# A change to a kernel

A Trainium2 kernel in Tile for eight cores. Each change is traced through the code before it is run; then its result is given, and at the end why.

## The inputs

From the reference program:

~~~python
D_MODEL = 1024
BATCH = 1
SEQ = 512
DEPTH = 2
D_FF = ((8 * D_MODEL // 3 + 127) // 128) * 128
FFN_HALF = 0.5
N_SUB = 3
ML_HEADS = 4
ML_QK = D_MODEL // 2
ML_V = D_MODEL
ML_DK = ML_QK // ML_HEADS
ML_DV = ML_V // ML_HEADS
ML_CHUNK = 64
ML_IN = 2 * ML_QK + 2 * ML_V + 2 * ML_HEADS
MB_EXPAND = 2
MB_DI = MB_EXPAND * D_MODEL
MB_HEADDIM = 64
MB_HEADS = MB_DI // MB_HEADDIM
MB_GROUPS = 4
MB_HPG = MB_HEADS // MB_GROUPS
MB_STATE = 128
MB_CONV = 4
MB_CHUNK = 128
MB_CONV_DIM = MB_DI + 2 * MB_GROUPS * MB_STATE
MB_IN = 2 * MB_DI + 2 * MB_GROUPS * MB_STATE + MB_HEADS
N_MLSTM_LAYERS = (DEPTH + 1) // 2
N_MAMBA_LAYERS = DEPTH // 2
EPS = 1e-6
kernel_name = "hybrid_mlstm_mamba2_macaron_adaln"
_drawn_inputs = setup_float32
def setup_float32(seed: int = 0) -> dict:
    key = jax.random.key(0)
    ks = jax.random.split(key, 24)
    D = D_MODEL
    nrm = lambda k, shape, fan_in: jax.random.normal(k, shape, jnp.float32) * (fan_in ** -0.5)
    u_dt = jax.random.uniform(ks[17], (N_MAMBA_LAYERS, MB_HEADS), jnp.float32)
    dt0 = jnp.exp(u_dt * (math.log(0.1) - math.log(1e-3)) + math.log(1e-3))
    ig_b = 0.5 * jax.random.normal(ks[12], (N_MLSTM_LAYERS, ML_HEADS), jnp.float32)
    fg_b = 3.0 + 3.0 * jax.random.uniform(ks[13], (N_MLSTM_LAYERS, ML_HEADS), jnp.float32)
    return {
        "x": jax.random.normal(ks[0], (BATCH, SEQ, D), jnp.float32),
        "c": jax.random.normal(ks[1], (BATCH, D), jnp.float32),
        "ada_w": 0.5 * nrm(ks[2], (DEPTH, D, 3 * N_SUB * D), D),
        "ada_b": 0.02 * jax.random.normal(ks[3], (DEPTH, 3 * N_SUB * D), jnp.float32),
        "norm_pre": 1.0 + 0.1 * jax.random.normal(ks[4], (DEPTH, N_SUB, D), jnp.float32),
        "norm_post": 1.0 + 0.1 * jax.random.normal(ks[5], (DEPTH, N_SUB, D), jnp.float32),
        "ffn_w1": nrm(ks[6], (DEPTH, 2, D, D_FF), D),
        "ffn_w3": nrm(ks[7], (DEPTH, 2, D, D_FF), D),
        "ffn_w2": nrm(ks[8], (DEPTH, 2, D_FF, D), D_FF),
        "ml_w_in": nrm(ks[9], (N_MLSTM_LAYERS, D, ML_IN), D),
        "ml_b_gate": jnp.concatenate([ig_b, fg_b], axis=-1),
        "ml_norm_w": 1.0 + 0.1 * jax.random.normal(ks[10], (N_MLSTM_LAYERS, ML_V), jnp.float32),
        "ml_w_out": nrm(ks[11], (N_MLSTM_LAYERS, ML_V, D), ML_V),
        "mb_w_in": nrm(ks[14], (N_MAMBA_LAYERS, D, MB_IN), D),
        "mb_conv_w": nrm(ks[15], (N_MAMBA_LAYERS, MB_CONV, MB_CONV_DIM), MB_CONV),
        "mb_conv_b": 0.02 * jax.random.normal(ks[16], (N_MAMBA_LAYERS, MB_CONV_DIM), jnp.float32),
        "mb_dt_bias": dt0 + jnp.log(-jnp.expm1(-dt0)),
        "mb_A_log": jnp.log(jax.random.uniform(ks[18], (N_MAMBA_LAYERS, MB_HEADS), jnp.float32, 1.0, 16.0)),
        "mb_D": 1.0 + 0.1 * jax.random.normal(ks[19], (N_MAMBA_LAYERS, MB_HEADS), jnp.float32),
        "mb_norm_w": 1.0 + 0.1 * jax.random.normal(ks[20], (N_MAMBA_LAYERS, MB_DI), jnp.float32),
        "mb_w_out": nrm(ks[21], (N_MAMBA_LAYERS, MB_DI, D), MB_DI),
    }
def setup_float32(seed=0):
    import zlib
    import numpy as np
    out = dict(_drawn_inputs(seed))
    spreads = {}
    factors = {'mb_conv_b': 8.0, 'mb_D': 2.941}
    for name, (base, spread) in spreads.items():
        noise = np.random.default_rng([zlib.crc32(name.encode()), seed]).standard_normal(out[name].shape)
        drawn = base * np.exp(spread * noise) if base else spread * noise
        out[name] = __import__('jax').numpy.asarray(drawn.astype(out[name].dtype))
    for name, factor in factors.items():
        out[name] = (out[name] * factor).astype(out[name].dtype)
    return out
def setup_inputs():
    return {k: jnp.asarray(v).astype(jnp.bfloat16) for k, v in setup_float32(0).items()}
~~~

## The kernel

This version passes the check below. Parts that the changes do not touch are left out, as marked.

~~~python
from concourse import bass, mybir
import concourse.tile as tile
BF = mybir.dt.bfloat16
F32 = mybir.dt.float32
I32 = mybir.dt.int32
AF = mybir.ActivationFunctionType
OP = mybir.AluOpType
AX = mybir.AxisListType
ALL = [list(range(8))]
EPS = 1e-6
EPS_HI = 1.0223388671875e-3
EPS_LO = 1024 * EPS - EPS_HI
NH = 2
TOK = 512 // NH
OWN = TOK // 8
NT = TOK // 128
KF = (128, 128, 96)
# ... lines 18 to 33 left out
class Net:
    def __init__(self, tc, ins, outs, const, work, psum):
        self.tc, self.nc, self.ins, self.out = tc, tc.nc, ins, outs[0]
        self.const, self.work, self.psum = const, work, psum
        self.pid = self.nc.sync.partition_id()
    def sb(self, shape, dt, name, **kw):
        return self.const.tile(shape, dt, name=name, **kw)
    def wk(self, shape, dt, name, tag=None, **kw):
        return self.work.tile(shape, dt, name=name, tag=tag or name, **kw)
    def ps(self, shape, dt=F32, name="mm", tag=None, **kw):
        return self.psum.tile(shape, dt, name=name, tag=tag or name, **kw)
    def gate(self, dmas, inst):
        if inst is None:
            return
        for d in dmas:
            self.tc.add_manual_dep(
                d.ins,
                inst.ins.name,
                mybir.DependencyInfo(mybir.DependencyClass.Sync, mybir.DependencyReason.DATA),
                reason="paced load",
            )
# ... lines 55 to 61 left out
    def sigmoid(self, x, bias80, tag):
        nc = self.nc
        m, n = x.shape[0], x.shape[-1]
        s = self.wk([128, n], F32, tag)
        v = s[0:m, :]
        nc.scalar.activation(v, x, AF.Relu, bias=bias80[0:m, :])
        nc.scalar.activation(v, v, AF.Exp, scale=-1.0, bias=self.c80[0:m, :])
        nc.scalar.activation(v, v, AF.Ln, bias=1.0)
        nc.scalar.activation(v, v, AF.Exp, scale=-1.0)
        return v
    def consts(self):
        nc = self.nc
        self.ident = self.sb([128, 128], BF, "ident")
# ... lines 75 to 84 left out
        self.c80 = self.sb([128, 1], F32, "c80")
# ... lines 86 to 100 left out
    def load_x(self):
        nc, pid = self.nc, self.pid
# ... lines 103 to 106 left out
        pt = self.ps([128, 8, 64], BF, "xT", tag="mm")
# ... lines 108 to 114 left out
    def rows_to_cols(self, srcs, name):
        nc = self.nc
        n = sum(k for _, k in srcs)
        st = self.sb([n, 128], BF, name + "_r")
# ... lines 119 to 122 left out
        pt = self.ps([128, n], BF, name + "_p", tag="mm")
# ... lines 124 to 127 left out
    def load_small(self):
        ins, nc = self.ins, self.nc
# ... lines 130 to 134 left out
    def load_cols(self):
        ins = self.ins
# ... lines 137 to 142 left out
        t = self.sb([128, 3072], BF, f"ada{l}{s}", tag="ada", bufs=2)
        d = self.nc.sync.dma_start(out=t[:], in_=self.ins["ada_w"][l, :, s * 3072:(s + 1) * 3072])
        return t, [d]
    def mods(self, l, s, adaw):
        nc, tc = self.nc, self.tc
        pm = self.ps([128, 24], F32, "pmod", tag="sm")
        for b in range(24):
            nc.tensor.matmul(pm[:, b:b + 1], lhsT=adaw[:, b * 128:(b + 1) * 128], rhs=self.cact[:],
                             start=True, stop=True)
        mp = self.sb([128, 24], F32, f"mp{l}{s}")
        nc.vector.tensor_copy(mp[:], pm[:])
        mg = self.sb([128, 8, 24], F32, f"mg{l}{s}")
        with tc.collective(replica_groups=ALL, shared_outs=[mg[:]], sems=1, stream="m") as cc:
            inc = cc.remote_dma_broadcast_einops(mg[:], mp[:], remote_sem=cc.sems[0], repeat="R p f -> S p R f")
            cc.wait_inc(cc.sems[0], inc, acquire=[mg[:]])
        m = self.sb([128, 24], F32, f"mod{l}{s}")
        self.mod_in = nc.vector.tensor_reduce(m[:], mg[:].rearrange("p r b -> p b r"), axis=AX.X, op=OP.add)
        nc.vector.tensor_add(m[:], m[:], self.adab[l][:, s * 24:(s + 1) * 24])
        i = l * 3 + s
        gp = self.norms[:, i * 8:(i + 1) * 8]
        gq = self.norms[:, 48 + i * 8:48 + (i + 1) * 8]
        P1 = self.sb([128, 8], F32, f"P1{l}{s}")
        G = self.sb([128, 8], F32, f"G{l}{s}")
        nc.vector.scalar_tensor_tensor(P1[:], m[:, 8:16], 1.0, gp, OP.add, OP.mult)
        nc.vector.scalar_tensor_tensor(G[:], m[:, 16:24], 1.0 if s == 1 else 0.5, gq, OP.mult, OP.mult)
        return P1, m, G
    def meansq(self, p, sq, n):
        self.nc.tensor.matmul(p, lhsT=self.meanw[0:2, :], rhs=self.epsr[:, 0:n], start=True, stop=False)
# ... lines 171 to 177 stand in the diff
        sq = self.wk([128, 8, OWN], BF, f"sqx{h}")
        nc.scalar.activation(sq[:], x[:], AF.Square)
# ... lines 180 to 195 stand in the diff
        with tc.collective(replica_groups=ALL, shared_outs=[rec[:]], sems=1, stream=f"h{h}") as cc:
            inc = cc.remote_dma_broadcast_einops(rec[:], part[:], remote_sem=cc.sems[0],
# ... lines 198 to 204 stand in the diff
        y = self.wk([128, 8, OWN], F32, f"y{h}")
        pt = self.ps([128, W + OWN], F32, "ych", tag="ch")
        py = pt[:, 0:W]
        if not scaled:
            slots = [rec[:, r, :] for r in range(8)]
        else:
            rf = rec[:].rearrange("p (g e) f -> p g e f", e=2)
            s8 = self.wk([128, 4, 2 * OWN], F32, f"s8{h}")
            nc.vector.tensor_tensor(s8[:], rf[:, :, 0, W:W + 2 * OWN], rf[:, :, 1, W:W + 2 * OWN], OP.add)
            s4 = self.wk([128, 4, OWN], F32, f"s4{h}")
            nc.vector.tensor_tensor(s4[:], s8[:, :, 0:OWN], s8[:, :, OWN:2 * OWN], OP.add)
            l4 = self.wk([128, 4, OWN], F32, f"l4{h}")
            nc.scalar.activation(l4[:], s4[:], AF.Ln)
            rb = self.wk([128, 4, OWN], BF, f"rb{h}")
            nc.scalar.activation(rb[:], l4[:], AF.Exp, scale=-0.5)
            t4 = self.wk([128, 4, W], BF, f"t4{h}")
            nc.vector.tensor_tensor(t4[:], rf[:, :, 0, 0:W], rf[:, :, 1, 0:W], OP.add)
# ... lines 222 to 258 stand in the diff
        t3 = self.sb([128, 8, 352], BF, f"w3_{l}{w}", tag="w3", bufs=2)
        t2 = self.sb([128, 3, 1024], BF, f"w2_{l}{w}", tag="w2", bufs=2)
        w2 = ins["ffn_w2"][l, w]
        a = [nc.sync.dma_start(out=t1[:], in_=ins["ffn_w1"][l, w].rearrange("(c p) f -> p c f", p=128))]
# ... lines 263 to 289 stand in the diff
        hd = pid // 2
        q = self.sb([128, 8, 128], BF, "ml_q")
        k = self.sb([128, 8, 128], BF, "ml_k")
        v = self.sb([128, 8, 130], BF, "ml_v")
        o = self.sb([128, 8, 128], BF, "ml_o")
        wo = self.sb([128, 1024], BF, "ml_wo")
        gt = self.sb([128, 8, 8], BF, "ml_gt")
        bg = self.sb([128, 2], BF, "ml_bg")
        nw = self.sb([128, 1], BF, "ml_nw")
        ds = [
            nc.sync.dma_start(out=q[:], in_=w[:, :, bass.ds(hd * 128, 128)]),
            nc.sync.dma_start(out=k[:], in_=w[:, :, bass.ds(hd * 128 + 512, 128)]),
            nc.sync.dma_start(out=v[:, :, 0:128], in_=w[:, :, bass.ds(pid * 128 + 1024, 128)]),
            nc.sync.dma_start(out=v[:, :, 128:129], in_=w[:, :, bass.ds(hd + 3072, 1)]),
            nc.sync.dma_start(out=v[:, :, 129:130], in_=w[:, :, bass.ds(hd + 3076, 1)]),
            nc.sync.dma_start(out=o[:], in_=w[:, :, bass.ds(pid * 128 + 2048, 128)]),
            nc.sync.dma_start(out=wo[:], in_=ins["ml_w_out"][0]),
            nc.sync.dma_start(out=bg[:, 0:1], in_=ins["ml_b_gate"][0:1, bass.ds(hd, 1)].to_broadcast([128, 1])),
# ... lines 308 to 333 stand in the diff
            pv = self.ps([128, 130], F32, "pv", tag="mm")
            for c in range(8):
                nc.tensor.matmul(pv[:], lhsT=ha[:, c, (128 // OWN) * j:(128 // OWN) * (j + 1), :].rearrange("p r f -> p (r f)"), rhs=wv[:, c, :], start=(c == 0),
                                 stop=(c == 7))
            v = self.sb([128, 128], BF, f"v{T0 + j}")
# ... lines 339 to 346 stand in the diff
        nc.scalar.activation(ab[:], gat[:, 1, :], AF.Abs)
        nc.scalar.activation(ab[:], ab[:], AF.Exp, scale=-1.0)
        nc.scalar.activation(ab[:], ab[:], AF.Ln, bias=1.0)
        nc.vector.tensor_scalar(mn[:], gat[:, 1, :], 0.0, None, OP.min)
        nc.vector.tensor_tensor(lf[:], mn[:], ab[:], OP.subtract)
        st["lf"].append(lf)
        pF = self.ps([128, NT], F32, "pF", tag="sm")
        for j in range(NT):
            prev = [st["lf"][t // NT][:, t % NT:t % NT + 1] for t in range(T0 + j)]
            for i, l in enumerate(prev):
                nc.tensor.matmul(pF[:, j:j + 1], lhsT=self.onesf[:], rhs=l, start=(i == 0), stop=False)
            nc.tensor.matmul(pF[:, j:j + 1], lhsT=self.trif[:], rhs=lf[:, j:j + 1], start=(len(prev) == 0), stop=True)
        F = self.wk([128, NT], F32, "Fcol")
        nc.vector.tensor_copy(F[:], pF[:])
# ... lines 361 to 371 stand in the diff
        st["M"].append(M)
        em = self.wk([128, TOK], F32, "em")
        nc.vector.tensor_tensor(em[:], prow[:, 1, :], M[:], OP.add)
        nc.scalar.activation(em[:], em[:], AF.Exp, scale=-1.0)
        nc.vector.tensor_scalar(em[:], em[:], 1e15, None, OP.min)
        st["k"].append(k)
        st["v"] += vs
        pn = self.ps([128, TOK], F32, "pn", tag="acc")
        pd = self.ps([128, TOK], F32, "pden", tag="acc")
        S = T0 + NT
        for i in range(S):
# ... lines 383 to 387 left out
            ui = st["u"][i // NT][:, i % NT:i % NT + 1]
            E = self.wk([128, TOK], F32, "E")
            dg = off + (128 if i >= T0 else 0)
            if dg < TOK:
                nc.scalar.activation(E[:, dg:], M[:, dg:], AF.Exp, scale=-1.0, bias=ui)
            if i >= T0:
                ex = self.wk([128, 128], F32, "ex")
                nc.vector.tensor_scalar(ex[:], M[:, off:off + 128], ui, 0.0, OP.subtract, OP.max)
                nc.scalar.activation(E[:, off:off + 128], ex[:], AF.Exp, scale=-1.0)
                nc.vector.tensor_tensor(E[:, off:off + 128], E[:, off:off + 128], self.trif[:], OP.mult)
            P = self.wk([128, TOK], BF, "P")
# ... lines 399 to 412 stand in the diff
        pss = self.ps([128, TOK], F32, "pss", tag="sm")
        gs = []
        for i, (t, g) in enumerate(zip(hs, gates)):
            if g is None:
                gb = self.wk([128, TOK], BF, f"gat{i}")
                nc.vector.tensor_copy(gb[:], t)
                sq = self.wk([128, TOK], BF, "hsq")
                nc.scalar.activation(sq[:], t, AF.Square)
            else:
                sq = self.wk([128, TOK], BF, "hsq")
                nc.scalar.activation(sq[:], t, AF.Square)
                gb = self.wk([128, TOK], BF, f"gat{i}")
                nc.vector.tensor_tensor(gb[:], t, g, OP.mult)
            nc.tensor.matmul(pss[:], lhsT=self.onesb[:], rhs=sq[:], start=(i == 0), stop=(i == len(hs) - 1))
            gs.append(gb[:])
        hi = part[:, :, 8 * OWN:9 * OWN]
        sv = self.wk([128, TOK], F32, "ssv")
        if bias is None:
            nc.vector.tensor_scalar(sv[:], pss[:], scale, 0.5 * EPS, OP.mult, OP.add)
        else:
            nc.vector.scalar_tensor_tensor(sv[:], pss[:], scale, bias[:], OP.mult, OP.add)
# ... lines 434 to 505 stand in the diff
        if h == 0:
            nc.vector.memset(pre[:, :, 0:3], 0.0)
        else:
            nc.vector.tensor_copy(pre[:, :, 0:3], st["pre"][:, :, TOK:TOK + 3])
# ... lines 510 to 516 stand in the diff
                nc.scalar.activation(pre[:, i, 3:], pp[:], AF.Identity)
            pc = self.ps([128, TOK], F32, "pconv", tag="mm")
            for k in range(4):
# ... lines 520 to 531 stand in the diff
        nc.scalar.activation(ab[:], ab[:], AF.Exp, scale=-1.0)
        nc.scalar.activation(ab[:], ab[:], AF.Ln, bias=1.0)
        nc.vector.scalar_tensor_tensor(dt[:], dr[:], 0.0, ab[:], OP.max, OP.add)
        dA = self.wk([128, NT, 4], F32, "dA")
        nc.vector.tensor_tensor(dA[:], dt[:], A[:].unsqueeze(1).to_broadcast([128, NT, 4]), OP.mult)
        pa = self.ps([128, NT + 1, 4], F32, "pa", tag="sm")
# ... lines 538 to 545 left out
        na = self.wk([128, NT, 4], F32, "nacol")
        nc.vector.tensor_scalar(na[:], a[:, 0:NT, :], -1.0, None, OP.mult)
        hi = self.wk([128, NT, 4], BF, "ahi")
# ... lines 549 to 554 stand in the diff
            px = self.ps([128, 3, 128], BF, "px", tag="mm")
            for i in range(3):
                nc.tensor.transpose(px[:, i, :], xc[:, i, j * 128:(j + 1) * 128], self.ident[:])
            nc.vector.tensor_tensor(
                xdt[:, j, :].rearrange("p (h d) -> p h d", h=4), px[:, 0:2, :].rearrange("p c (h d) -> p (c h) d", h=2),
                dt[:, j, :].unsqueeze(2).to_broadcast([128, 4, 64]), OP.mult)
# ... lines 561 to 566 stand in the diff
        pcb = self.ps([128, NB, 128], F32, "pcb", tag="mm")
        b0 = 0
        for i in range(NT):
            n = NT - i
            nc.tensor.matmul(pcb[:, b0:b0 + n, :], lhsT=xc[:, 2, i * 128:(i + 1) * 128], rhs=xc[:, 3, i * 128:TOK],
# ... lines 572 to 577 stand in the diff
            pr = self.ps([128, NB, 128], F32, "prw", tag="mm")
            b = 0
            for i in range(NT):
                for j in range(i, NT):
                    o = pr[:, b, :]
                    nc.tensor.matmul(o, lhsT=hi[:, j, hd:hd + 1].to_broadcast([128, 128]), rhs=self.ident[:], start=True, stop=False)
                    nc.tensor.matmul(o, lhsT=lo[:, j, hd:hd + 1].to_broadcast([128, 128]), rhs=self.ident[:], start=False, stop=(i != j))
                    if i == j:
                        nc.tensor.matmul(o, lhsT=self.ident[:], rhs=self.negm[:], start=False, stop=True)
                    b += 1
            b = 0
            for i in range(NT):
                n = NT - i
                nc.scalar.activation(Wm[:, hd, b:b + n, :], pr[:, b:b + n, :], AF.Exp, bias=na[:, i, hd:hd + 1])
                b += n
            if h:
                pr2 = self.ps([128, TOK], F32, "prw2", tag="mm")
                for j in range(NT):
                    o = pr2[:, j * 128:(j + 1) * 128]
# ... lines 597 to 602 stand in the diff
        ys, gates = [], []
        for c in range(2):
            py = self.ps([128, TOK], F32, "py", tag="acc")
            for e in range(2):
# ... lines 607 to 614 left out
                if h:
                    nc.tensor.matmul(o, lhsT=st["state"][:, hd * 64:(hd + 1) * 64], rhs=cex[:, hd, :], start=False, stop=True)
            y = self.wk([128, TOK], F32, f"ym{c}")
            nc.vector.scalar_tensor_tensor(y[:], xc[:, c, :], Dc[:, c:c + 1], py[:], OP.mult, OP.add)
# ... lines 619 to 624 stand in the diff
            nc.vector.tensor_tensor(ws[:], a[:, NT:NT + 1, :].to_broadcast([128, NT, 4]), a[:, 0:NT, :], OP.subtract)
            nc.scalar.activation(ws[:], ws[:], AF.Exp)
            pst = self.ps([128, 256], F32, "pst", tag="mm")
            for j in range(NT):
                xw = self.wk([128, 4, 64], BF, "xw")
                nc.vector.tensor_tensor(xw[:], xdt[:, j, :].rearrange("p (h d) -> p h d", h=4),
                                        ws[:, j, :].unsqueeze(2).to_broadcast([128, 4, 64]), OP.mult)
                nc.tensor.matmul(pst[:], lhsT=xdt_f[j][:], rhs=xw[:].rearrange("p h d -> p (h d)"), start=(j == 0), stop=(j == NT - 1))
# ... lines 633 to 641 stand in the diff
        with tc.collective(replica_groups=ALL, shared_outs=[xa[:]], sems=1, stream=f"h{h}") as cc:
            inc = cc.remote_dma_broadcast_einops(xa[:], xb[:], remote_sem=cc.sems[0], repeat="R p c f -> S p c R f")
            cc.wait_inc(cc.sems[0], inc, acquire=[xa[:]])
        for j in range(NT):
            o = self.wk([128, 8, 128], BF, "ot")
            pt = self.ps([128, 8, 128], BF, "pot", tag="mm")
            for c in range(8):
                nc.tensor.transpose(pt[:, c, :], xa[:, c, (128 // OWN) * j:(128 // OWN) * (j + 1), :].rearrange("p r f -> p (r f)"), self.ident[:])
            nc.scalar.activation(o[:, 0:4], pt[:, 0:4], AF.Identity)
            nc.vector.tensor_copy(o[:, 4:8], pt[:, 4:8])
            r0 = h * TOK + j * 128
            nc.sync.dma_start(out=self.out[0, r0:r0 + 128, :], in_=o[:].rearrange("p c f -> p (c f)"))
def kernel(tc, ins, outs):
    with tc.tile_pool(name="const", bufs=1) as const, \
            tc.tile_pool(name="work", bufs=1) as work, \
            tc.tile_pool(name="psum", bufs=1, space=bass.MemoryType.PSUM) as psum:
        PS = {"mm": 4, "acc": 2, "sm": 1, "ch": 1}
# ... lines 659 to 664 stand in the diff
        ada, wts, late = {}, {}, {}
        def load(sub, inst):
            ada[sub], a = net.load_ada(*sub)
            if sub[1] == 1:
                wts[sub], b, late[sub] = net.load_ml() if sub[0] == 0 else net.load_mb()
            else:
                wts[sub], b, late[sub] = net.load_ffn(sub[0], sub[1] // 2)
            net.gate(a + b, inst)
        net.load_x()
        load(subs[0], None)
        net.load_cols()
# ... lines 676 to 698 stand in the diff
~~~

## The check

Each version is built for the chip and then run in the instruction-level simulator with its race detector on. The run must end, and the outputs must be finite and agree with the reference within bounds. A version can fail by a data race, a semaphore race, a deadlock, NaN or inf, wrong values, a read of memory that it has not written, or a refusal by the build. The simulator fills memory that was never written with NaN and refuses most reads of bytes that still belong to an earlier tile. Tile gives a tile its slot at its first write; tiles of one tag take their slots in the order in which the code first writes them, while other ready work may be reordered; a deadlock over slots is found when the kernel is built.

## Change 1, to the kernel above

~~~diff
--- before.py
+++ after.py
@@ -171,7 +171,7 @@
         for c in range(8):
             self.nc.tensor.matmul(p, lhsT=self.meanw[:], rhs=sq[:, c, :], start=False, stop=(c == 7))
         return p
-    def pre(self, h, mod, mixer):
+    def pre(self, h, mod, mixer, ha):
         nc, tc = self.nc, self.tc
         P1, m, _ = mod
         x = self.x[h]
@@ -180,16 +180,18 @@
         t = self.wk([128, 8, OWN], F32, f"hx{h}")
         hm = self.wk([128, 8, OWN], BF, f"hm{h}")
         nc.vector.tensor_tensor(t[:], x[:], P1[:].unsqueeze(2).to_broadcast([128, 8, OWN]), OP.mult)
+        yield
         ss = self.ps([128, OWN], F32, "ssx", tag="sm")
         r = self.rsqrt(self.meansq(ss[:], sq, OWN), OWN, f"x{h}")
         nc.vector.tensor_tensor(t[:], t[:], r[:].unsqueeze(1).to_broadcast([128, 8, OWN]), OP.mult)
         nc.vector.tensor_tensor(hm[:], t[:], m[:, 0:8].unsqueeze(2).to_broadcast([128, 8, OWN]), OP.add)
-        ha = self.wk([128, 8, 8, OWN], BF, f"hall{h}")
+        t = self.wk([128, 8, 8, OWN], BF, f"hall{h}")
         pat = "R p c f -> S p c R f" if mixer else "R p c f -> S p R c f"
-        with tc.collective(replica_groups=ALL, shared_outs=[ha[:]], sems=1, stream=f"h{h}") as cc:
-            inc = cc.remote_dma_broadcast_einops(ha[:], hm[:], remote_sem=cc.sems[0], repeat=pat)
-            cc.wait_inc(cc.sems[0], inc, acquire=[ha[:]])
-        return ha
+        with tc.collective(replica_groups=ALL, shared_outs=[t[:]], sems=1, stream=f"h{h}") as cc:
+            inc = cc.remote_dma_broadcast_einops(t[:], hm[:], remote_sem=cc.sems[0], repeat=pat)
+            cc.wait_inc(cc.sems[0], inc, acquire=[t[:]])
+        ha[h] = t
+        yield
     def a2a(self, h, part, width):
         tc = self.tc
         rec = self.wk([128, 8, width], BF, f"rec{h}", tag=f"rec{h}")
@@ -198,7 +200,7 @@
                                                  rearrange="R p S f -> S p R f")
             cc.wait_inc(cc.sems[0], inc, acquire=[rec[:]])
         return rec
-    def post(self, h, rec, mod, scaled):
+    def post(self, h, rec, mod, scaled, hook):
         nc = self.nc
         _, _, G = mod
         W = 8 * OWN
@@ -222,37 +224,46 @@
             t4v = t4[:].rearrange("p g (c f) -> p g c f", c=8)
             nc.vector.tensor_tensor(t4v, t4v, rb[:].unsqueeze(2).to_broadcast([128, 4, 8, OWN]), OP.mult)
             slots = [t4[:, r, :] for r in range(4)]
-        first = None
         for i, v in enumerate(slots):
             m = nc.tensor.matmul(py, lhsT=self.ident[:], rhs=v, start=(i == 0), stop=(i == len(slots) - 1))
-            first = first or m
+            if i == 0 and hook:
+                hook(m)
         sq = self.wk([128, 8, OWN], BF, f"sqy{h}")
         nc.scalar.activation(sq[:], py.rearrange("p (c f) -> p c f", c=8), AF.Square)
         nc.vector.tensor_tensor(y[:], py.rearrange("p (c f) -> p c f", c=8),
                                 G[:].unsqueeze(2).to_broadcast([128, 8, OWN]), OP.mult)
+        yield
         r = self.rsqrt(self.meansq(pt[:, W:W + OWN], sq, OWN), OWN, f"y{h}")
         nc.vector.tensor_tensor(y[:], y[:], r[:].unsqueeze(1).to_broadcast([128, 8, OWN]), OP.mult)
         x = self.x[h]
         nc.vector.tensor_tensor(x[:], x[:], y[:], OP.add)
-        return first
     def down(self, h, srcs, wts, part, W):
         nc = self.nc
-        last = None
         pv = part[:, :, 0:8 * OWN].rearrange("p s (c f) -> p c s f", c=8)
-        per = max(1, 512 // TOK)
-        for d in range(0, 8, per):
-            pd = self.ps([128, per, TOK], F32, "dn", tag="mm")
-            for e in range(per):
-                for k, (s, w) in enumerate(zip(srcs, wts)):
-                    last = nc.tensor.matmul(pd[:, e, :], lhsT=w[:, (d + e) * 128:(d + e + 1) * 128], rhs=s,
-                                            start=(k == 0), stop=(k == len(srcs) - 1))
-            src = pd[:].rearrange("p e (s f) -> p e s f", s=8)
-            for e in range(per):
-                if (d + e) % 4 != 3:
-                    nc.scalar.activation(pv[:, d + e], src[:, e], AF.Identity)
-                else:
-                    nc.vector.tensor_copy(pv[:, d + e], src[:, e])
-        return last
+        pds = [self.ps([128, 2, TOK], F32, "dn", tag="mm") for _ in range(4)]
+        K = len(srcs)
+        def mm(d, e, k):
+            c = 2 * d + e
+            nc.tensor.matmul(pds[d][:, e, :], lhsT=wts[k][:, c * 128:(c + 1) * 128], rhs=srcs[k],
+                             start=(k == 0 and e == 0), stop=(k == K - 1 and e == 1))
+        for d in range(4):
+            for e in range(2):
+                for k in range(K - 1):
+                    mm(d, e, k)
+        if K > 1:
+            yield
+        for d in range(4):
+            for e in range(2):
+                mm(d, e, K - 1)
+            src = pds[d][:].rearrange("p e (s f) -> p e s f", s=8)
+            dst = pv[:, 2 * d:2 * d + 2]
+            if d == 3:
+                nc.scalar.activation(dst[:, 0], src[:, 0], AF.Identity)
+                nc.vector.tensor_copy(dst[:, 1], src[:, 1])
+            elif d == 1:
+                nc.vector.tensor_copy(dst, src)
+            else:
+                nc.scalar.activation(dst, src, AF.Identity)
     def load_ffn(self, l, w):
         nc, ins = self.nc, self.ins
         t1 = self.sb([128, 8, 352], BF, f"w1_{l}{w}", tag="w1", bufs=2)
@@ -263,27 +274,29 @@
         b = [nc.sync.dma_start(out=t3[:], in_=ins["ffn_w3"][l, w].rearrange("(c p) f -> p c f", p=128))]
         b += [nc.sync.dma_start(out=t2[:, 0:2, :], in_=w2[0:256, :].rearrange("(c p) f -> p c f", p=128)),
               nc.sync.dma_start(out=t2[0:96, 2, :], in_=w2[256:352, :])]
-        return (t1, t3, t2), a, b
-    def ffn(self, h, ha, wt):
+        return (lambda: (t1, t3, t2)), a, b
+    def ffn(self, h, ha, wt, out):
         nc = self.nc
         t1, t3, t2 = wt
         gs = []
-        first = None
         for f, m in enumerate(KF):
-            p = self.ps([128, 2, TOK], F32, "up", tag="mm")
+            p = self.ps([128, 2, TOK], F32, "up", tag="mm" if f == 1 else "acc")
             for e, w in enumerate((t1, t3)):
                 for c in range(8):
-                    i = nc.tensor.matmul(p[0:m, e, :], lhsT=w[:, c, f * 128:f * 128 + m], rhs=ha[:, :, c, :],
-                                         start=(c == 0), stop=(c == 7))
-                    first = first or i
-            s = self.sigmoid(p[0:m, 0, :], self.c80, f"sig{f % 2}")
-            g = self.wk([128, TOK], BF, f"g{f}{h}")
-            nc.vector.tensor_tensor(s, s, p[0:m, 0, :], OP.mult)
-            nc.vector.tensor_tensor(g[0:m, :], s, p[0:m, 1, :], OP.mult)
-            gs.append(g[0:m, :])
+                    nc.tensor.matmul(p[0:m, e, :], lhsT=w[:, c, f * 128:f * 128 + m], rhs=ha[:, :, c, :],
+                                     start=(c == 0), stop=(c == 7))
+                if e == 0:
+                    s = self.sigmoid(p[0:m, 0, :], self.c80, f"sig{f % 2}")
+                    nc.vector.tensor_tensor(s, s, p[0:m, 0, :], OP.mult)
+                else:
+                    g = self.wk([128, TOK], BF, f"g{f}{h}")
+                    nc.vector.tensor_tensor(g[0:m, :], s, p[0:m, 1, :], OP.mult)
+                    gs.append(g[0:m, :])
+                yield
         part = self.wk([128, 8, 8 * OWN], BF, f"part{h}", tag=f"part{h}")
-        last = self.down(h, gs, [t2[0:m, k, :] for k, m in enumerate(KF)], part, 8 * OWN)
-        return self.a2a(h, part, 8 * OWN), first, last
+        yield from self.down(h, gs, [t2[0:m, k, :] for k, m in enumerate(KF)], part, 8 * OWN)
+        out[h] = self.a2a(h, part, 8 * OWN)
+        yield
     def load_ml(self):
         nc, ins, pid = self.nc, self.ins, self.pid
         w = ins["ml_w_in"][0].rearrange("(c p) f -> p c f", p=128)
@@ -308,26 +321,30 @@
             nc.sync.dma_start(out=bg[:, 1:2], in_=ins["ml_b_gate"][0:1, bass.ds(hd + 4, 1)].to_broadcast([128, 1])),
             nc.sync.dma_start(out=nw[:], in_=ins["ml_norm_w"][0, :].rearrange("(p o) -> p o", o=1)),
         ]
-        nwf = self.sb([128, 1], F32, "ml_nwf")
-        nc.vector.tensor_copy(nwf[:], nw[:])
         ws = self.sb([128, 1024], BF, "ml_ws")
-        nc.vector.tensor_scalar(ws[:], wo[:], nwf[:], None, OP.mult)
-        return (q, k, v, o, ws, bg), ds[0:2], ds[2:]
+        def prep():
+            nwf = self.sb([128, 1], F32, "ml_nwf")
+            nc.vector.tensor_copy(nwf[:], nw[:])
+            nc.vector.tensor_scalar(ws[:], wo[:], nwf[:], None, OP.mult)
+            return q, k, v, o, ws, bg
+        return prep, ds[0:2], ds[2:]
     def proj(self, ha, w, name, m=128):
         p = self.ps([128, TOK], F32, name, tag="mm")
         for c in range(8):
-            i = self.nc.tensor.matmul(p[0:m, :], lhsT=w[:, c, :], rhs=ha[:, c, :, :], start=(c == 0), stop=(c == 7))
-        return p, i
-    def mlstm(self, h, ha, wt, st):
+            self.nc.tensor.matmul(p[0:m, :], lhsT=w[:, c, :], rhs=ha[:, c, :, :], start=(c == 0), stop=(c == 7))
+        return p
+    def mlstm(self, h, ha, wt, out, st):
         nc = self.nc
         wq, wk_, wv, wo, wout, bg = wt
         T0 = h * NT
-        pq, first = self.proj(ha, wq, "pq")
+        pq = self.proj(ha, wq, "pq")
         q = self.sb([128, TOK], BF, f"q{h}")
         nc.scalar.activation(q[:], pq[:], AF.Identity, scale=128 ** -0.5)
-        pk, _ = self.proj(ha, wk_, "pk")
+        yield
+        pk = self.proj(ha, wk_, "pk")
         k = self.sb([128, TOK], BF, f"k{h}")
         nc.vector.tensor_copy(k[:], pk[:])
+        yield
         gat = self.wk([128, 2, NT], F32, "gat")
         vs = []
         for j in range(NT):
@@ -339,8 +356,10 @@
             nc.scalar.activation(v[:], pv[:, 0:128], AF.Identity)
             nc.vector.tensor_tensor(gat[:, :, j], pv[:, 128:130], bg[:], OP.add)
             vs.append(v)
-        po, _ = self.proj(ha, wo, "po")
+        yield
+        po = self.proj(ha, wo, "po")
         so = self.sigmoid(po[:], self.c80, "so")
+        yield
         lf = self.sb([128, NT], F32, f"lf{h}")
         ab = self.wk([128, NT], F32, "lfa")
         mn = self.wk([128, NT], F32, "lfm")
@@ -361,11 +380,13 @@
         u = self.sb([128, NT], F32, f"u{h}")
         nc.vector.tensor_tensor(u[:], gat[:, 0, :], F[:], OP.subtract)
         st["u"].append(u)
+        yield
         prow = self.ps([128, 2, TOK], F32, "prow", tag="mm")
         for i, col in enumerate((u, F)):
             for j in range(NT):
                 nc.tensor.matmul(prow[:, i, j * 128:(j + 1) * 128], lhsT=col[:, j:j + 1].to_broadcast([128, 128]),
                                  rhs=self.identf[:], start=True, stop=True)
+        yield
         M = self.sb([128, TOK], F32, f"M{h}")
         init = 0.0 if h == 0 else st["M"][h - 1][:, TOK - 1:TOK]
         nc.vector.tensor_tensor_scan(M[:], prow[:, 0, :], self.zero[:], init, OP.max, OP.max)
@@ -399,14 +420,15 @@
             nc.vector.tensor_tensor(P[:, off:], psc[:, off:], E[:, off:], OP.mult)
             nc.tensor.matmul(pn[:, off:], lhsT=st["v"][i][:], rhs=P[:, off:], start=(i == 0), stop=(i == S - 1))
             nc.tensor.matmul(pd[:, off:], lhsT=self.onesb[:], rhs=P[:, off:], start=(i == 0), stop=(i == S - 1))
+            yield
         den = self.wk([128, TOK], F32, "den")
         nc.scalar.activation(den[:], pd[:], AF.Abs)
         nc.vector.tensor_tensor(den[:], den[:], em[:], OP.max)
         nc.vector.scalar_tensor_tensor(den[:], den[:], 0.5 * EPS, den[:], OP.mult, OP.mult)
         hT = self.wk([128, TOK], F32, "hT")
         nc.scalar.activation(hT[:], pn[:], AF.Identity)
-        return self.gated_out(h, [hT[:]], [so], [wout[:]], 1.0 / 256, den), first
-    def gated_out(self, h, hs, gates, wts, scale, bias):
+        yield from self.gated_out(h, [hT[:]], [so], [wout[:]], 1.0 / 256, den, out)
+    def gated_out(self, h, hs, gates, wts, scale, bias, out):
         nc = self.nc
         W = 8 * OWN + 2 * OWN
         part = self.wk([128, 8, W], BF, f"partx{h}", tag=f"partx{h}")
@@ -434,72 +456,74 @@
         ss = sv[:].rearrange("p (s f) -> p s f", s=8)
         nc.vector.tensor_copy(hi, ss)
         nc.vector.tensor_tensor(part[:, :, 9 * OWN:10 * OWN], ss, hi, OP.subtract)
-        last = self.down(h, gs, wts, part, W)
-        return self.a2a(h, part, W), last
+        yield from self.down(h, gs, wts, part, W)
+        out[h] = self.a2a(h, part, W)
+        yield
     def load_mb(self):
         nc, ins, pid = self.nc, self.ins, self.pid
         w = ins["mb_w_in"][0].rearrange("(c p) f -> p c f", p=128)
         grp = pid // 2
         ds = []
-        def ld(out, in_):
-            ds.append(nc.sync.dma_start(out=out, in_=in_))
+        rs = []
+        def ld(out, in_, to=None):
+            (ds if to is None else to).append(nc.sync.dma_start(out=out, in_=in_))
         x = self.sb([128, 8, 256], BF, "mb_x")
         z = self.sb([128, 8, 256], BF, "mb_z")
         B = self.sb([128, 8, 128], BF, "mb_B")
         C = self.sb([128, 8, 128], BF, "mb_C")
         dtw = self.sb([128, 8, 4], BF, "mb_dt")
         wo = self.sb([128, 2, 1024], BF, "mb_wo")
+        rows = self.sb([22, 128], BF, "mb_rows")
+        for r, (name, lead) in enumerate((("mb_conv_w", 4), ("mb_conv_b", 1))):
+            base = 16 * r
+            for k in range(lead):
+                src = (lambda st, n: ins[name][0, k, bass.ds(st, n)]) if lead == 4 else (
+                    lambda st, n: ins[name][0, bass.ds(st, n)])
+                ld(rows[base + 4 * k:base + 4 * k + 2, :], src(pid * 256, 256).rearrange("(c p) -> c p", p=128), rs)
+                ld(rows[base + 4 * k + 2:base + 4 * k + 3, :], src(grp * 128 + 2048, 128).rearrange("(c p) -> c p", p=128), rs)
+                ld(rows[base + 4 * k + 3:base + 4 * k + 4, :], src(grp * 128 + 2560, 128).rearrange("(c p) -> c p", p=128), rs)
+        ld(rows[20:22, :], ins["mb_norm_w"][0, :].rearrange("(c p) -> c p", p=128), rs)
+        hv = self.sb([128, 3, 4], BF, "mb_hv")
+        for i, nme in enumerate(("mb_dt_bias", "mb_A_log", "mb_D")):
+            ld(hv[:, i, :], ins[nme][0:1, :].to_broadcast([128, 4]), rs)
         ld(x[:], w[:, :, bass.ds(pid * 256 + 2048, 256)])
         ld(B[:], w[:, :, bass.ds(grp * 128 + 4096, 128)])
         ld(C[:], w[:, :, bass.ds(grp * 128 + 4608, 128)])
         ld(dtw[:], w[:, :, bass.ds(pid * 4 + 5120, 4)])
         ld(z[:], w[:, :, bass.ds(pid * 256, 256)])
         ld(wo[:], ins["mb_w_out"][0].rearrange("(c p) f -> p c f", p=128))
-        rows = self.sb([22, 128], BF, "mb_rows")
-        for r, (name, lead) in enumerate((("mb_conv_w", 4), ("mb_conv_b", 1))):
-            base = 16 * r
-            for k in range(lead):
-                src = (lambda st, n: ins[name][0, k, bass.ds(st, n)]) if lead == 4 else (
-                    lambda st, n: ins[name][0, bass.ds(st, n)])
-                ld(rows[base + 4 * k:base + 4 * k + 2, :], src(pid * 256, 256).rearrange("(c p) -> c p", p=128))
-                ld(rows[base + 4 * k + 2:base + 4 * k + 3, :], src(grp * 128 + 2048, 128).rearrange("(c p) -> c p", p=128))
-                ld(rows[base + 4 * k + 3:base + 4 * k + 4, :], src(grp * 128 + 2560, 128).rearrange("(c p) -> c p", p=128))
-        ld(rows[20:22, :], ins["mb_norm_w"][0, :].rearrange("(c p) -> c p", p=128))
-        hv = self.sb([128, 3, 4], BF, "mb_hv")
-        for i, nme in enumerate(("mb_dt_bias", "mb_A_log", "mb_D")):
-            ld(hv[:, i, :], ins[nme][0:1, :].to_broadcast([128, 4]))
-        pt = self.ps([128, 22], BF, "mb_rp", tag="sm")
-        nc.tensor.transpose(pt[:], rows[:], self.ident[0:22, 0:22])
-        cols = self.sb([128, 22], F32, "mb_cols")
-        nc.vector.tensor_copy(cols[:], pt[:])
-        diag = self.sb([128, 16, 128], BF, "mb_diag")
-        for i in range(16):
-            nc.vector.tensor_scalar(diag[:, i, :], self.ident[:], cols[:, i:i + 1], None, OP.mult)
-        ws = self.sb([128, 2, 1024], BF, "mb_ws")
-        for i in range(2):
-            nc.vector.tensor_scalar(ws[:, i, :], wo[:, i, :], cols[:, 20 + i:21 + i], None, OP.mult)
-        b80 = self.sb([128, 4], F32, "mb_b80")
-        nc.vector.tensor_scalar(b80[:], cols[:, 16:20], 80.0, None, OP.add)
-        dtb = self.sb([128, 4], F32, "mb_dtb")
-        nc.vector.tensor_copy(dtb[:], hv[:, 0, :])
-        A = self.sb([128, 4], F32, "mb_A")
-        nc.scalar.activation(A[:], hv[:, 1, :], AF.Exp)
-        nc.vector.tensor_scalar(A[:], A[:], -1.0, None, OP.mult)
-        Dc = self.sb([128, 2], F32, "mb_Dc")
-        for j in range(2):
-            for e in range(2):
-                nc.vector.tensor_copy(Dc[64 * e:64 * e + 64, j:j + 1], hv[64 * e:64 * e + 64, 2, 2 * j + e:2 * j + e + 1])
-        return (x, z, B, C, dtw, ws, cols, diag, dtb, A, Dc, b80), ds[0:1], ds[1:]
-    def mamba(self, h, ha, wt, st):
+        def prep():
+            pt = self.ps([128, 22], BF, "mb_rp", tag="sm")
+            nc.tensor.transpose(pt[:], rows[:], self.ident[0:22, 0:22])
+            cols = self.sb([128, 22], F32, "mb_cols")
+            nc.vector.tensor_copy(cols[:], pt[:])
+            diag = self.sb([128, 16, 128], BF, "mb_diag")
+            for i in range(16):
+                nc.vector.tensor_scalar(diag[:, i, :], self.ident[:], cols[:, i:i + 1], None, OP.mult)
+            ws = self.sb([128, 2, 1024], BF, "mb_ws")
+            for i in range(2):
+                nc.vector.tensor_scalar(ws[:, i, :], wo[:, i, :], cols[:, 20 + i:21 + i], None, OP.mult)
+            b80 = self.sb([128, 4], F32, "mb_b80")
+            nc.vector.tensor_scalar(b80[:], cols[:, 16:20], 80.0, None, OP.add)
+            dtb = self.sb([128, 4], F32, "mb_dtb")
+            nc.vector.tensor_copy(dtb[:], hv[:, 0, :])
+            A = self.sb([128, 4], F32, "mb_A")
+            nc.scalar.activation(A[:], hv[:, 1, :], AF.Exp)
+            nc.vector.tensor_scalar(A[:], A[:], -1.0, None, OP.mult)
+            Dc = self.sb([128, 2], F32, "mb_Dc")
+            for j in range(2):
+                for e in range(2):
+                    nc.vector.tensor_copy(Dc[64 * e:64 * e + 64, j:j + 1], hv[64 * e:64 * e + 64, 2, 2 * j + e:2 * j + e + 1])
+            return x, z, B, C, dtw, ws, cols, diag, dtb, A, Dc, b80
+        return prep, rs + ds[0:1], ds[1:]
+    def mamba(self, h, ha, wt, out, st):
         nc = self.nc
         wx, wz, wB, wC, wdt, wout, cols, diag, dtb, A, Dc, b80 = wt
-        first = None
         pdt = self.ps([128, NT, 4], F32, "pdt", tag="sm")
         for j in range(NT):
             for c in range(8):
-                i = nc.tensor.matmul(pdt[:, j, :], lhsT=ha[:, c, (128 // OWN) * j:(128 // OWN) * (j + 1), :].rearrange("p r f -> p (r f)"), rhs=wdt[:, c, :],
+                nc.tensor.matmul(pdt[:, j, :], lhsT=ha[:, c, (128 // OWN) * j:(128 // OWN) * (j + 1), :].rearrange("p r f -> p (r f)"), rhs=wdt[:, c, :],
                                      start=(c == 0), stop=(c == 7))
-                first = first or i
         dr = self.wk([128, NT, 4], F32, "dr")
         nc.vector.tensor_tensor(dr[:], pdt[:], dtb[:].unsqueeze(1).to_broadcast([128, NT, 4]), OP.add)
         pre = self.sb([128, 4, TOK + 3], BF, f"pre{h}")
@@ -510,7 +534,7 @@
         st["pre"] = pre
         xc = self.sb([128, 4, TOK], BF, f"xc{h}")
         for i, w in enumerate((wx[:, :, 0:128], wx[:, :, 128:256], wB[:], wC[:])):
-            pp, _ = self.proj(ha, w, "pp")
+            pp = self.proj(ha, w, "pp")
             if i % 2:
                 nc.vector.tensor_copy(pre[:, i, 3:], pp[:])
             else:
@@ -520,12 +544,14 @@
                 nc.tensor.matmul(pc[:], lhsT=diag[:, 4 * k + i, :], rhs=pre[:, i, k:k + TOK], start=(k == 0), stop=(k == 3))
             sg = self.sigmoid(pc[:], b80[:, i:i + 1], f"sig{i % 2}")
             nc.vector.scalar_tensor_tensor(xc[:, i, :], pc[:], cols[:, 16 + i:17 + i], sg, OP.add, OP.mult)
+            yield
         sz = []
         for i in range(2):
-            pz, _ = self.proj(ha, wz[:, :, i * 128:(i + 1) * 128], "pz")
+            pz = self.proj(ha, wz[:, :, i * 128:(i + 1) * 128], "pz")
             s = self.wk([128, TOK], BF, f"sz{i}")
             nc.vector.tensor_tensor(s[:], self.sigmoid(pz[:], self.c80, f"sig{i % 2}"), pz[:], OP.mult)
             sz.append(s)
+            yield
         dt = self.wk([128, NT, 4], F32, "dt")
         ab = self.wk([128, NT, 4], F32, "dab")
         nc.scalar.activation(ab[:], dr[:], AF.Abs)
@@ -549,6 +575,7 @@
         lo = self.wk([128, NT, 4], BF, "alo")
         nc.vector.tensor_copy(hi[:], a[:, 0:NT, :])
         nc.vector.tensor_tensor(lo[:], a[:, 0:NT, :], hi[:], OP.subtract)
+        yield
         xdt = self.wk([128, NT, 256], BF, "xdt")
         xdt_f = []
         for j in range(NT):
@@ -561,6 +588,7 @@
             bt = self.wk([128, 128], BF, f"btok{j}")
             nc.scalar.activation(bt[:], px[:, 2, :], AF.Identity)
             xdt_f.append(bt)
+        yield
         blocks = [(i, j) for i in range(NT) for j in range(i, NT)]
         NB = len(blocks)
         cb = self.wk([128, NB, 128], BF, "cb")
@@ -572,6 +600,7 @@
                              start=True, stop=True)
             b0 += n
         nc.vector.tensor_copy(cb[:], pcb[:])
+        yield
         Wm = self.wk([128, 4, NB, 128], BF, "Wm")
         cex = self.wk([128, 4, TOK], BF, "cex") if h else None
         for hd in range(4):
@@ -597,6 +626,7 @@
                     nc.tensor.matmul(o, lhsT=hi[:, j, hd:hd + 1].to_broadcast([128, 128]), rhs=self.ident[:], start=True, stop=False)
                     nc.tensor.matmul(o, lhsT=lo[:, j, hd:hd + 1].to_broadcast([128, 128]), rhs=self.ident[:], start=False, stop=True)
                 nc.scalar.activation(cex[:, hd, :], pr2[:], AF.Exp)
+            yield
         nc.vector.tensor_tensor(Wm[:], Wm[:], cb[:].unsqueeze(1).to_broadcast([128, 4, NB, 128]), OP.mult)
         if h:
             nc.vector.tensor_tensor(cex[:], cex[:], xc[:, 3, :].unsqueeze(1).to_broadcast([128, 4, TOK]), OP.mult)
@@ -619,6 +649,7 @@
             nc.vector.tensor_tensor(y[:], y[:], sz[c][:], OP.mult)
             ys.append(y[:])
             gates.append(None)
+            yield
         if h < NH - 1:
             assert h == 0 and NH == 2
             ws = self.wk([128, NT, 4], F32, "wsd")
@@ -633,9 +664,10 @@
             state = self.sb([128, 256], BF, f"state{h}")
             nc.vector.tensor_copy(state[:], pst[:])
             st["state"] = state
-        return self.gated_out(h, ys, gates, [wout[:, 0, :], wout[:, 1, :]], 1.0 / 512, None), first
+        yield from self.gated_out(h, ys, gates, [wout[:, 0, :], wout[:, 1, :]], 1.0 / 512, None, out)
     def finish(self, h):
         nc, tc = self.nc, self.tc
+        yield
         xb = self.wk([128, 8, OWN], BF, f"hm{h}")
         nc.vector.tensor_copy(xb[:], self.x[h][:])
         xa = self.wk([128, 8, 8, OWN], BF, f"hall{h}")
@@ -659,6 +691,10 @@
         orig = psum.tile
         net = Net(tc, ins, outs, const, work, psum)
         net.ps = lambda shape, dt=F32, name="mm", tag=None: orig(shape, dt, name=name, tag=tag or name, bufs=PS[tag or name])
+        with tc.manual_schedule(engines={mybir.EngineType.PE}):
+            drive(tc, net)
+def drive(tc, net):
+    if True:
         net.consts()
         net.load_small()
         subs = [(l, s) for l in range(2) for s in range(3)]
@@ -676,23 +712,47 @@
         mods = {subs[0]: net.mods(0, 0, ada[0, 0])}
         net.gate(late[0, 0], net.mod_in)
         st = {"lf": [], "u": [], "M": [], "k": [], "v": []}
-        ha = [net.pre(h, mods[0, 0], False) for h in range(NH)]
-        prev = None
+        ha = {}
+        for h in range(NH):
+            for _ in net.pre(h, mods[0, 0], False, ha):
+                pass
+        def chain(h, rec, l, s, nxt, hook):
+            yield from net.post(h, rec, mods[l, s], s == 1, hook)
+            if nxt:
+                yield from net.pre(h, mods[nxt], nxt[1] == 1, ha)
+            else:
+                yield from net.finish(h)
+        PLAN = {"f": (2, 3, 5), "l": (3, 4, 5), "m": (2, 3, 5)}
+        MODS = {"f": 5, "l": 4, "m": 6}
+        pend = None
+        hold = [None]
+        ready = {subs[0]: wts[subs[0]]()}
         for n, (l, s) in enumerate(subs):
             nxt = subs[n + 1] if n + 1 < len(subs) else None
-            cur, ha = ha, []
+            kind = "f" if s != 1 else ("l" if l == 0 else "m")
             for h in range(NH):
-                if s == 1:
-                    (r, _), f = net.mlstm(h, cur[h], wts[l, s], st) if l == 0 else net.mamba(h, cur[h], wts[l, s], st)
+                out = {}
+                if kind == "f":
+                    main = net.ffn(h, ha[h], ready[l, s], out)
+                elif kind == "l":
+                    main = net.mlstm(h, ha[h], ready[l, s], out, st)
                 else:
-                    r, f, _ = net.ffn(h, cur[h], wts[l, s])
-                if h == 0 and nxt:
-                    load(nxt, prev or f)
-                    mods[nxt] = net.mods(*nxt, ada[nxt])
-                prev = net.post(h, r, mods[l, s], s == 1)
-                if h == 0 and nxt:
-                    net.gate(late[nxt], prev)
-                if nxt:
-                    ha.append(net.pre(h, mods[nxt], nxt[1] == 1))
-                else:
-                    net.finish(h)
+                    main = net.mamba(h, ha[h], ready[l, s], out, st)
+                for i, _ in enumerate(main):
+                    if n == 0 and h == 0 and i == 0:
+                        load(nxt, net.mod_in)
+                    if pend and i in PLAN[kind]:
+                        next(pend, None)
+                    if h == 0 and nxt and i == MODS[kind]:
+                        mods[nxt] = net.mods(*nxt, ada[nxt])
+                        ready[nxt] = wts[nxt]()
+                for _ in pend or ():
+                    pass
+                def hook(inst, n=n, h=h, nxt=nxt):
+                    if h == 0 and nxt:
+                        net.gate(late[nxt], inst)
+                    if h == 1 and n + 2 < len(subs):
+                        load(subs[n + 2], inst)
+                pend = chain(h, out[h], l, s, nxt, hook)
+        for _ in pend:
+            pass
~~~

### Trace

**Step 1. Hunks in order.**
- `pre` becomes a generator with two yields. The gathered tile (tag `hall{h}`) is rebound to `t` and stored as `ha[h] = t`.
- `post` is a generator with one yield. `hook(m)` fires on the first identity matmul. Its bank is tag `ch`.
- `down`: four `dn` tiles of tag `mm`, new start/stop flags, a yield before the last k, and wider drains.
- `load_ffn`, `load_ml` and `load_mb` return a callable. The `mb` rows and `hv` move into the early DMA list.
- `ffn`: `up` uses `acc` for f=0 and f=2, `mm` for f=1; it yields six times before `down`.
- `mlstm`, `mamba`, `gated_out` and `finish` gain yields; the result goes to `out[h]`.
- The driver wraps everything in `manual_schedule(engines={PE})`, weaves `pend` into `main` by `PLAN` and places the next `mods` by `MODS`.

**Step 2. Flags in `down`.** TOK=256, so `[128, 2, 256]` F32 is 2048 bytes, exactly one bank. Does e=1 lack a start? With K=3 and d=0 the order is (e0,k0,start), (e0,k1), (e1,k0,no start), (e1,k1), and after the yield (e0,k2), (e1,k2,stop). The Trainium skill on PSUM says that a first matmul clears the written-bits of the whole bank on the quadrants it writes. Output is 128 partitions, so all four quadrants clear. (e1,k0) then finds clear bits on columns 256..511 and overwrites; the rest add. The groups use disjoint columns and no second start falls in the bank. For K=2 the order is e0k0 start, e1k0, e0k1, e1k1. For K=1 the first loop is empty, and `mm(d,0,0)` starts while `mm(d,1,0)` overwrites. `stop=(k == K - 1 and e == 1)` precedes every drain. The sums are right in all three cases.

**Step 3. Drains.** `dst = pv[:, 2 * d:2 * d + 2]` is `[128, 2, 8, 32]`: partition plus three free dimensions, matching `src`. Chunks 0..7 are each covered once (d=3 split into two). At d=3 ScalarE and VectorE read one bank; Tile serialises two engines on one bank of a tensor. ScalarE and VectorE may both read PSUM and write bf16 SBUF.

**Step 4. `ffn` bank sharing.** The e=0 half is read by `sigmoid` and the multiply while e=1 matmuls, traced afterwards, write the same bank. Is that a collision? The same bank tracking orders them, and the start at e=1 clears bits, not data, of a finished half. `s` of f=0 (`sig0`) is consumed at e=1 of f=0, before f=2 takes `sig0`. The index `ha[:, :, c, :]` beside `"R p c f -> S p c R f"` looks odd, but both are identical in the version stated to pass; this change alters neither operand nor layout.

**Step 5. PSUM slots under fixed PE order.** Can PE reach a tile whose slot is released only by later PE work? `mm`=4, `acc`=2, `sm`=1, `ch`=1: eight banks. `down` holds four `mm` tiles over its yield: for `ffn` that is i=6, where neither `PLAN` (2,3,5) nor `MODS` (5) acts. For `mamba` the yields are 0..3, 4..5, 6, 7, 8, 9..12, 13..14, then `down` at 15; its last hook point is 6. For `mlstm` K=1 gives no yield there. `prow` (`mm`) spans i=5, where `pend` uses only `sm`. `pn` and `pden` (`acc`) span loop yields from 6 on, past the plan. The printed `pdt`, `pF` and `pss` are read out before the next yield; `pa`'s full consumption lies partly in omitted lines, and its `a` is used before the yield. `finish` takes `mm` for `pot` at i=5 of the last `ffn`, before `dn` is written, and the f=1 `up` tile is drained by work already traced. `ch` has one chain alive, because `for _ in pend or (): pass` drains it before the next is made.

**Step 6. `pend` steps and names.** next 1: `post` up to `y`; next 2: the rest of `post`, and `pre` up to its first yield; next 3: broadcast and `ha[h]`. `chain(0,n)` runs in `main(n,1)`, so `ha[0]` is renewed before `main(n+1,0)`. `chain(1,n)` runs in `main(n+1,0)`, so `ha[1]` precedes `main(n+1,1)`. `mods[nxt]` is set in `main(n,0)`, before either chain asks for it. `out[h]` is set before `main` ends. `hook` binds n, h and nxt as defaults.

**Step 7. Loads before uses.** `subs[1]` is loaded at n=0, h=0, i=0 and used at i=5. `subs[n+2]` is loaded by the hook of `chain(1,n)` at the first plan point of `main(n+1,0)`: i=2 (f), 3 (l), 2 (m), against `MODS` 5, 4, 6. Last trip: `subs[5]` loads in `main(4,0)` at i=2 and its `mods` run at i=6. So `ada[nxt]` and `wts[nxt]` exist.

**Step 8. Late gates that point forward.** `ready[nxt] = wts[nxt]()` is traced in `main(n,0)`, but `late[nxt]` waits for a matmul of `chain(0,n)`, traced in `main(n,1)`. Does a PE instruction between them need a late DMA? `load_ml`'s `prep` has only VectorE work. `load_mb`'s `prep` has one PE transpose, reading `rows`, which is in `rs` and so in the early list, gated at i=2 of that same `main(3,0)`, earlier on PE. In `load_mb`'s `prep`, only the VectorE scaling of `wo` waits on late data. VectorE is outside the manual set and its ready work may pass. Nothing before `main(n+1,0)` reads `ws`. No cycle arises.

**Step 9. Weight slots.** `w1`, `w2`, `w3` and `ada` have two slots. Loading (1,0) during `main(2,0)` reuses (0,0), last read in `main(0,1)`. (1,2) during `main(4,0)` reuses (0,2), last read in `main(2,1)`. `ada` of `subs[n+2]` reuses that of `subs[n]`, whose `mods` are already traced. No load waits for later PE work to free its slot.

**Step 10. Collectives.** Streams `h0`, `h1` and `m` keep one order on every core, since the trace does not branch by core. On each h stream gather and exchange still alternate, and each exchange depends on the preceding gather through data. `hall{h}`, `rec{h}` and `hm{h}` keep their tags, and `acquire=[t[:]]` names the new tile. The increments are unchanged.

**Step 11. Moved reads in `load_mb`.** `rows` partitions 0..15, 16..19 and 20..21 are written by the same DMAs, and `hv` likewise, before `prep`. `return prep, rs + ds[0:1], ds[1:]` covers every DMA.

**Step 12. Weighing.** No fault follows. The riskiest access is the e=1 half in `down`, written with no start; `start=(k == 0 and e == 0)` over one whole bank closes it. The remaining doubt is the fixed PE order meeting forward gates; the early `rs` list closes the one PE case. The forecast is that the version passes.

Verdict before the run: it passes the check (chance of passing: 77 in 100).

### Result

The version passed the check.

## Why change 1 passed

A near version deadlocked:

~~~text
concourse.bass_interp.DeadlockException: Deadlock detected!
Core 0, ins I-1548, InstDMACopy from kernel.py::468 deadlocked waiting for instruction I-1816, InstMatmult from kernel.py::228 to complete in instruction I-1548
Core 0, ins I-1549, InstDMACopy from kernel.py::468 deadlocked waiting for instruction I-1816, InstMatmult from kernel.py::228 to complete in instruction I-1549
Core 0, ins I-1549, InstDMACopy from kernel.py::468 deadlocked waiting for instruction I-1548, InstDMACopy from kernel.py::468 to start in instruction I-1549
Core 0, ins I-1550, InstDMACopy from kernel.py::468 deadlocked waiting for instruction I-1549, InstDMACopy from kernel.py::468 to start in instruction I-1550
[cut]
~~~

From that version to this one (the hunks that bear on the fault; one other is left out):

~~~diff
--- before.py
+++ after.py
@@ -465,6 +465,7 @@
         grp = pid // 2
         ds = []
-        def ld(out, in_):
-            ds.append(nc.sync.dma_start(out=out, in_=in_))
+        rs = []
+        def ld(out, in_, to=None):
+            (ds if to is None else to).append(nc.sync.dma_start(out=out, in_=in_))
         x = self.sb([128, 8, 256], BF, "mb_x")
         z = self.sb([128, 8, 256], BF, "mb_z")
@@ -473,4 +474,17 @@
         dtw = self.sb([128, 8, 4], BF, "mb_dt")
         wo = self.sb([128, 2, 1024], BF, "mb_wo")
+        rows = self.sb([22, 128], BF, "mb_rows")
+        for r, (name, lead) in enumerate((("mb_conv_w", 4), ("mb_conv_b", 1))):
+            base = 16 * r
+            for k in range(lead):
+                src = (lambda st, n: ins[name][0, k, bass.ds(st, n)]) if lead == 4 else (
+                    lambda st, n: ins[name][0, bass.ds(st, n)])
+                ld(rows[base + 4 * k:base + 4 * k + 2, :], src(pid * 256, 256).rearrange("(c p) -> c p", p=128), rs)
+                ld(rows[base + 4 * k + 2:base + 4 * k + 3, :], src(grp * 128 + 2048, 128).rearrange("(c p) -> c p", p=128), rs)
+                ld(rows[base + 4 * k + 3:base + 4 * k + 4, :], src(grp * 128 + 2560, 128).rearrange("(c p) -> c p", p=128), rs)
+        ld(rows[20:22, :], ins["mb_norm_w"][0, :].rearrange("(c p) -> c p", p=128), rs)
+        hv = self.sb([128, 3, 4], BF, "mb_hv")
+        for i, nme in enumerate(("mb_dt_bias", "mb_A_log", "mb_D")):
+            ld(hv[:, i, :], ins[nme][0:1, :].to_broadcast([128, 4]), rs)
         ld(x[:], w[:, :, bass.ds(pid * 256 + 2048, 256)])
         ld(B[:], w[:, :, bass.ds(grp * 128 + 4096, 128)])
@@ -479,17 +493,4 @@
         ld(z[:], w[:, :, bass.ds(pid * 256, 256)])
         ld(wo[:], ins["mb_w_out"][0].rearrange("(c p) f -> p c f", p=128))
-        rows = self.sb([22, 128], BF, "mb_rows")
-        for r, (name, lead) in enumerate((("mb_conv_w", 4), ("mb_conv_b", 1))):
-            base = 16 * r
-            for k in range(lead):
-                src = (lambda st, n: ins[name][0, k, bass.ds(st, n)]) if lead == 4 else (
-                    lambda st, n: ins[name][0, bass.ds(st, n)])
-                ld(rows[base + 4 * k:base + 4 * k + 2, :], src(pid * 256, 256).rearrange("(c p) -> c p", p=128))
-                ld(rows[base + 4 * k + 2:base + 4 * k + 3, :], src(grp * 128 + 2048, 128).rearrange("(c p) -> c p", p=128))
-                ld(rows[base + 4 * k + 3:base + 4 * k + 4, :], src(grp * 128 + 2560, 128).rearrange("(c p) -> c p", p=128))
-        ld(rows[20:22, :], ins["mb_norm_w"][0, :].rearrange("(c p) -> c p", p=128))
-        hv = self.sb([128, 3, 4], BF, "mb_hv")
-        for i, nme in enumerate(("mb_dt_bias", "mb_A_log", "mb_D")):
-            ld(hv[:, i, :], ins[nme][0:1, :].to_broadcast([128, 4]))
         def prep():
             pt = self.ps([128, 22], BF, "mb_rp", tag="sm")
@@ -515,5 +516,5 @@
                     nc.vector.tensor_copy(Dc[64 * e:64 * e + 64, j:j + 1], hv[64 * e:64 * e + 64, 2, 2 * j + e:2 * j + e + 1])
             return x, z, B, C, dtw, ws, cols, diag, dtb, A, Dc, b80
-        return prep, ds[0:1], ds[1:]
+        return prep, rs + ds[0:1], ds[1:]
     def mamba(self, h, ha, wt, out, st):
         nc = self.nc
~~~

With `manual_schedule(engines={mybir.EngineType.PE})` the matmul stream keeps the traced order, so no PE instruction may need a DMA gated on a later PE instruction. The tightest place is the Mamba weights. `ready[nxt] = wts[nxt]()` runs in `main` at h=0, and `prep` issues `nc.tensor.transpose(pt[:], rows[:], ...)`. The late list is gated by `net.gate(late[nxt], inst)` on the first identity matmul of `chain(0, n)`, which is traced only during the h=1 `main`. The line `return prep, rs + ds[0:1], ds[1:]` puts the `rows` DMAs in the early list, gated on a hook matmul at i=2 of the same `main`, before the transpose at i=5 (`MODS["f"]`, as that `main` is the `ffn` of n=3).

The near version returned `ds[0:1], ds[1:]` with `rows` inside `ds[1:]`. Its transpose waited for DMAs gated on a later matmul queued behind it on PE. The message fits: InstDMACopy I-1548 and I-1549 wait for InstMatmult I-1816. By the line numbers of the diffs, line 468 is the `ds.append(...)` in `ld` of `load_mb`, and line 228 is the identity matmul in `post`. The message names no tensors. The part shown has I-1548 waiting for no earlier copy, so I-1548 and I-1549 are more likely the loads of `B` and `C`, the first two of `ds[1:]`; the row loads stand later in that list, under the same gate. The transpose itself is not in the part of the message shown.

The `start=(k == 0 and e == 0)` hunk does not bear on the cycle. The PSUM page's rule covers it: a first matmul clears the bits of its whole bank, so the e=1 half finds clear bits and overwrites.

The trace in hindsight. The forecast was right. Step 8 decided it: it found the one PE read in a `prep` and the early `rs` list that frees it. Step 2 settles the new flags. Step 5 rested partly on left-out lines (`pa`, part of the `mlstm` loop), and said so only for `pa`. The pass settles its slot doubt and the forward-gate doubt of step 12 for the simulator; no chip run is shown.

To carry over. When one engine's order is fixed and loads are gated on its instructions, check for each instruction there that no DMA feeding it is gated on a later one, setup transposes inside deferred helpers included.
